# A change to a kernel

A Trainium2 kernel in Tile for eight cores. Each change is traced through the code before it is run; then its result is given, and at the end why.

## The inputs

From the reference program:

~~~python
D_MODEL = 1024
BATCH = 1
SEQ = 512
DEPTH = 2
D_MIX = D_MODEL
LRU_WIDTH = D_MIX // 2
LRU_BLOCKS = 8
LRU_BLOCK = LRU_WIDTH // LRU_BLOCKS
LRU_CONV = 4
LRU_C = 8.0
RET_HEADS = 4
RET_WIDTH = D_MIX // 4
RET_HEAD_DIM = RET_WIDTH // RET_HEADS
RET_CHUNK = 128
ROPE_BASE = 10000.0
HG_HEADS = 4
HG_WIDTH = D_MIX // 4
HG_HEAD_DIM = HG_WIDTH // HG_HEADS
HG_CHUNK = 64
IN_SPLITS = [LRU_WIDTH, LRU_WIDTH] + [RET_WIDTH] * 4 + [HG_WIDTH] * 4
IN_COLS = sum(IN_SPLITS)
D_FF = ((8 * D_MODEL // 3 + 255) // 256) * 256
FFN_CONV = 3
NORM_EPS = 1e-6
kernel_name = "hymba_style_rglru_retention_hgrn2_convffn"
_drawn_inputs = setup_float32
def setup_float32(seed: int = 0) -> dict:
    key = jax.random.key(0)
    ks = jax.random.split(key, 24)
    f32 = jnp.float32
    nrm = lambda k, shape, s: jax.random.normal(k, shape, f32) * s
    u = jax.random.uniform(ks[9], (DEPTH, LRU_WIDTH), f32, 0.9, 0.999)
    a0 = u ** (1.0 / LRU_C)
    lam = jnp.log(a0) - jnp.log1p(-a0)
    return {
        "x": nrm(ks[0], (BATCH, SEQ, D_MODEL), 1.0),
        "norm1_w": 1.0 + nrm(ks[1], (DEPTH, D_MODEL), 0.02),
        "w_in": nrm(ks[2], (DEPTH, D_MODEL, IN_COLS), D_MODEL ** -0.5),
        "lru_conv_w": nrm(ks[3], (DEPTH, LRU_CONV, LRU_WIDTH), LRU_CONV ** -0.5),
        "lru_conv_b": nrm(ks[4], (DEPTH, LRU_WIDTH), 0.01),
        "lru_wa": nrm(ks[5], (DEPTH, LRU_BLOCKS, LRU_BLOCK, LRU_BLOCK), LRU_BLOCK ** -0.5),
        "lru_ba": nrm(ks[6], (DEPTH, LRU_WIDTH), 0.01),
        "lru_wx": nrm(ks[7], (DEPTH, LRU_BLOCKS, LRU_BLOCK, LRU_BLOCK), LRU_BLOCK ** -0.5),
        "lru_bx": nrm(ks[8], (DEPTH, LRU_WIDTH), 0.01),
        "lru_lambda": lam,
        "ret_norm_w": 1.0 + nrm(ks[10], (DEPTH, RET_WIDTH), 0.02),
        "hg_lower_bounds": nrm(ks[11], (DEPTH, HG_WIDTH), 0.5),
        "hg_norm_w": 1.0 + nrm(ks[12], (DEPTH, HG_WIDTH), 0.02),
        "w_out": nrm(ks[13], (DEPTH, D_MIX, D_MODEL), D_MIX ** -0.5),
        "norm2_w": 1.0 + nrm(ks[14], (DEPTH, D_MODEL), 0.02),
        "ffn_w_up": nrm(ks[15], (DEPTH, D_MODEL, 2 * D_FF), D_MODEL ** -0.5),
        "ffn_conv_w": nrm(ks[16], (DEPTH, FFN_CONV, 2 * D_FF), FFN_CONV ** -0.5),
        "ffn_conv_b": nrm(ks[17], (DEPTH, 2 * D_FF), 0.01),
        "ffn_w_down": nrm(ks[18], (DEPTH, D_FF, D_MODEL), D_FF ** -0.5),
        "final_norm_w": 1.0 + nrm(ks[19], (D_MODEL,), 0.02),
    }
def setup_float32(seed=0):
    import zlib
    import numpy as np
    out = dict(_drawn_inputs(seed))
    spreads = {}
    factors = {'lru_ba': 64.0,
     'lru_bx': 64.0,
     'ret_norm_w': 6.514,
     'hg_lower_bounds': 2.922,
     'hg_norm_w': 6.799,
     'norm2_w': 2.776,
     'ffn_conv_b': 5.553,
     'final_norm_w': 8.037,
     'lru_conv_b': 4.355}
    for name, (base, spread) in spreads.items():
        noise = np.random.default_rng([zlib.crc32(name.encode()), seed]).standard_normal(out[name].shape)
        drawn = base * np.exp(spread * noise) if base else spread * noise
        out[name] = __import__('jax').numpy.asarray(drawn.astype(out[name].dtype))
    for name, factor in factors.items():
        out[name] = (out[name] * factor).astype(out[name].dtype)
    return out
def setup_inputs():
    return {k: jnp.asarray(v).astype(jnp.bfloat16) for k, v in setup_float32(0).items()}
~~~

## The kernel

This version passes the check below. Parts that the changes do not touch are left out, as marked.

~~~python
import numpy as np
import ml_dtypes
import concourse.bass as bass
from concourse import mybir
BF = mybir.dt.bfloat16
F32 = mybir.dt.float32
U16 = mybir.dt.uint16
A = mybir.AluOpType
AF = mybir.ActivationFunctionType
X = mybir.AxisListType.X
S = 512
HS = 256
D = 1024
DFF = 2816
FC = DFF // 8
FT = [(0, 128), (128, 128), (256, 96)]
EPS = 1e-6
GROUPS = [list(range(8))]
LEVELS = [1, 2, 4, 8, 16, 32]
GELU_C = 0.7978845608028654
EXPECT = None
MANUAL = None
def input_shard_spec():
    eight = ("core_a", "core_b", "hbm")
    return {
        "w_out": (None, None, eight),
        "ffn_w_down": (None, eight, None),
    }
def _bf(a):
    return np.ascontiguousarray(a.astype(ml_dtypes.bfloat16))
def _rope_tables():
    inv = 10000.0 ** (-np.arange(0, 64, 2, dtype=np.float64) / 64)
    ang = np.arange(S, dtype=np.float64)[None, :] * inv[:, None]
    cos, sin = np.cos(ang), np.sin(ang)
    base = np.concatenate([cos, cos, -sin, sin], axis=0)
    out = np.zeros((4, 128, 2, S), np.float64)
    t = np.arange(S, dtype=np.float64)
    for h in range(4):
        lg = np.log1p(-(2.0 ** (-5.0 - h)))
        out[h, :, 0] = base * np.exp(t * lg)
        out[h, :, 1] = base * np.exp(-t * lg) * (64.0 ** -0.5)
    return _bf(out.reshape(4 * 128, 2 * S))
def _level_masks():
    m = np.arange(128)[:, None]
    n = np.arange(64)[None, :]
    out = np.zeros((128, len(LEVELS), 64), np.uint16)
    for i, s in enumerate(LEVELS):
        out[:, i] = ((m // (2 * s)) == (n // s)) & ((m % (2 * s)) < s)
    return out.reshape(128, -1)
def _consts():
    eye = np.eye(128)
    tri = np.triu(np.ones((128, 128)))
    stk = np.concatenate([np.eye(64), np.eye(64)], 0)
    return _bf(np.concatenate([eye, tri, np.ones((128, 128)), tri, stk], axis=1))
def kernel(tc, ins, outs):
    nc = tc.nc
    out = outs[0]
    PE, DVE, ACT, POOL, SP = nc.tensor, nc.vector, nc.scalar, nc.gpsimd, nc.sync
# ... lines 59 to 61 left out
    with tc.sbuf_pool(name="const", bufs=1) as cp, tc.sbuf_pool(name="recv", bufs=1) as rp:
# ... lines 63 to 69 left out
        xr = cp.tile([128, 4, D], BF, name="xr")
        def load_x(i):
            SP.dma_start(out=xr[:, i, :], in_=ins["x"][0, i * 128:(i + 1) * 128, :])
        lam = cp.tile([128, 2], BF, name="lam")
        nrow = cp.tile([8, 128], BF, name="nrow")
        cst = cp.tile([128, 576], BF, name="cst")
        warm = cp.tile([128, 1], F32, name="warm")
        load_x(0)
        SP.dma_start(out=lam[:], in_=ins["lru_lambda"][:, bass.ds(o128, 128)].rearrange("l c -> c l"))
        load_x(1)
        SP.dma_start(out=cst[:], in_=c_cst[:])
        ACT.dma_start(out=nrow[:], in_=ins["norm1_w"][0].rearrange("(k p) -> k p", p=128))
        ident, pmask, ones, stk = cst[:, 0:128], cst[:, 128:512], cst[:, 256:384], cst[:, 512:576]
        prow = cp.tile([18, 128], BF, name="prow")
        orow = cp.tile([5, 128], BF, name="orow")
        POOL.memset(prow[:], 0.0)
        wA, wL, wo1, wo2, wu, wd = [], [], [], [], [], []
        for l in range(2):
            wA.append(cp.tile([128, 8, 4, 64], BF, name=f"wA{l}"))
            wL.append(cp.tile([128, 8, 2, 128], BF, name=f"wL{l}"))
            wo1.append(cp.tile([128, 4, 128], BF, name=f"wo1{l}"))
            wo2.append(cp.tile([128, 4, 128], BF, name=f"wo2{l}"))
            wu.append(cp.tile([128, 8, 2, FC], BF, name=f"wu{l}"))
            wd.append(cp.tile([128, 3, D], BF, name=f"wd{l}"))
        frow = cp.tile([16, FC], BF, name="frow")
        xown = cp.tile([128, 4, 128], BF, name="xown")
        pc = cp.tile([128, 18], F32, name="pc")
        po_ = cp.tile([128, 5], F32, name="po_")
        pn = cp.tile([128, 8], F32, name="pn")
        fp = cp.tile([128, 3, 16], F32, name="fp")
        mhalf = cp.tile([128, 4], F32, name="mhalf")
        POOL.memset(mhalf[:], -0.5)
        tiny = cp.tile([128, 1], F32, name="tiny")
        POOL.memset(tiny[:], 1e-30)
        ss0 = cp.tile([128, 2], F32, name="ss0")
        junk = [cp.tile([128, D], BF, name=f"junk{i}") for i in range(2)]
        t_y, t_u, t_a, t_b, t_e, chalf, nchalf = [cp.tile([128, 2], F32, name=f"tl{i}") for i in range(7)]
        with tc.manual_schedule(engines={mybir.EngineType.Activation, mybir.EngineType.DVE}):
            DVE.memset(warm[:], 0.0)
            ACT.activation(warm[:], warm[:], AF.Tanh)
            ACT.activation(junk[0][:], xr[:, 0, :], AF.Square, accum_out=ss0[:, 0:1])
            DVE.tensor_scalar(t_a[:], lam[:], -1.0, None, A.mult)
            DVE.tensor_tensor(t_a[:], t_a[:], lam[:], A.max)
            ACT.activation(t_y[:], t_a[:], AF.Exp, scale=-1.0)
            DVE.scalar_tensor_tensor(junk[1][:], xr[:, 1, :], 1.0, xr[:, 1, :], A.mult, A.mult, accum_out=ss0[:, 1:2])
            DVE.tensor_scalar(t_u[:], t_y[:], 1.0, None, A.add)
            ACT.activation(t_b[:], t_u[:], AF.Ln)
            ACT.activation(warm[:], warm[:], AF.Tanh)
            DVE.tensor_scalar(t_u[:], t_u[:], -1.0, None, A.add)
            DVE.tensor_scalar(t_e[:], t_u[:], 0.0, None, A.is_equal)
            DVE.tensor_scalar(t_u[:], t_u[:], 2.0 ** -24, None, A.max)
            DVE.reciprocal(t_u[:], t_u[:])
            DVE.tensor_scalar(t_a[:], lam[:], -1.0, 0.0, A.mult, A.max)
        R = {}
        for h in range(2):
            R["y1", h] = rp.tile([128, 8, HS], BF, name=f"y1a{h}")
            R["y2", h] = rp.tile([128, 12, HS], BF, name=f"y2a{h}")
            R["m", h] = rp.tile([128, 8, 260], BF, name=f"rm{h}")
            R["ms", h] = rp.tile([128, 8, 2], F32, name=f"rms{h}")
            R["d", h] = rp.tile([128, 8, HS], BF, name=f"rd{h}")
            R["n", h] = rp.tile([128, 8, 260], BF, name=f"rn{h}")
            R["ns", h] = rp.tile([128, 8, 2], F32, name=f"rns{h}")
        def program(arm, cc, wp, pm, pl_, pf_, px):
            keys = [(a, l, h) for l in range(2) for a in ("y1", "y2", "m", "ms", "d", "n", "ns") for h in range(2)]
            sems = dict(zip(keys, cc.sems))
            def psm(name="psm"):
                return pm.tile([128, 512], F32, name=name, tag="m")
            def psf(name="psf"):
                return pf_.tile([128, 512], F32, name=name, tag="f")
            def psx(name="psx"):
                return px.tile([128, 512], F32, name=name, tag="x")
            def w(shape, dt, name, bufs=1, tag=None):
                return wp.tile(shape, dt, name=name, tag=tag or name, bufs=bufs)
            def load_lru(l):
                for j in range(2):
                    SP.dma_start(out=wL[l][:, :, j, :], in_=ins["w_in"][l][:, bass.ds(o128 + j * 512, 128)].rearrange("(k p) c -> p k c", p=128))
            def load_head(l, order):
                for j in order:
                    SP.dma_start(out=wA[l][:, :, j, :], in_=ins["w_in"][l][:, bass.ds(hbase + j * 256, 64)].rearrange("(k p) c -> p k c", p=128))
            def load_out(l):
                wo = ins["w_out"][l]
                SP.dma_start(out=wo1[l][:], in_=wo[0:512, :].rearrange("(k p) c -> p k c", p=128))
                SP.dma_start(out=wo2[l][0:64], in_=wo[512:768, :].rearrange("(k p) c -> p k c", p=64))
                SP.dma_start(out=wo2[l][64:128], in_=wo[768:1024, :].rearrange("(k p) c -> p k c", p=64))
            def load_ffn(l):
                u = ins["ffn_w_up"][l]
                for k0 in range(0, 8, 4):
                    for j in range(2):
                        SP.dma_start(out=wu[l][:, k0:k0 + 4, j, :],
                                     in_=u[k0 * 128:(k0 + 4) * 128, bass.ds(fg + j * DFF, FC)].rearrange("(k p) c -> p k c", p=128))
                d = ins["ffn_w_down"][l]
                for i, (r0, rn) in enumerate(FT):
                    SP.dma_start(out=wd[l][0:rn, i, :], in_=d[r0:r0 + rn, :])
            def row(r, src):
                SP.dma_start(out=prow[r, :], in_=src)
            if arm == 0:
                wl = ins["w_in"][0]
                def lru_w(j):
                    SP.dma_start(out=wL[0][:, :, j, :], in_=wl[:, bass.ds(o128 + j * 512, 128)].rearrange("(k p) c -> p k c", p=128))
# ... lines 169 to 179 left out
                wbd = w([128, 2, 2, 128], BF, "wbd")
                POOL.memset(wbd[:], 0.0)
                for j, nm in enumerate(("lru_wa", "lru_wx")):
                    for b in range(2):
# ... lines 184 to 208 left out
            def transposed_bf(tile):
                return tile[:].bitcast(BF)
            def to_columns(rows, cols, n):
                pt = psx("ppc")
                PE.transpose(transposed_bf(pt)[:, 0:n], rows[:], ident[0:n, 0:n])
                DVE.tensor_copy(cols[:], transposed_bf(pt)[:, 0:n])
            def ffn_params():
                for i, (r0, rn) in enumerate(FT):
                    pt = psx("pfp")
                    PE.transpose(transposed_bf(pt)[0:rn, 0:16], frow[:, r0:r0 + rn], ident[0:16, 0:16])
                    DVE.tensor_copy(fp[0:rn, i, :], transposed_bf(pt)[0:rn, 0:16])
                    if arm == 0:
                        DVE.tensor_scalar(fp[0:rn, i, 6:12], fp[0:rn, i, 6:12], 0.5, None, A.mult)
                        DVE.tensor_scalar(fp[0:rn, i, 14:16], fp[0:rn, i, 14:16], 0.5, None, A.mult)
            nwh = w([128, 2], F32, "nwh")
            if arm == 0:
                hb = w([128, 4], F32, "hb")
            else:
# ... lines 227 to 230 left out
                hd = w([128, 1], F32, "hd")
                POOL.memset(fA[:], 0.5)
                POOL.memset(fB[:], 0.5)
                xks = []
                for h in range(2):
                    xks.append([w([128, 128], BF, f"xk{h}{i}") for i in range(7)])
            def consts():
                DVE.tensor_scalar(nwh[:], pc[:, 14:16], 0.5, None, A.mult)
                if arm == 0:
                    DVE.tensor_scalar(hb[:], pc[:, 10:14], 0.5, None, A.mult)
                    DVE.tensor_tensor(t_b[:], t_b[:], t_u[:], A.mult)
                    DVE.tensor_tensor(t_b[:], t_b[:], t_e[:], A.add)
                    DVE.tensor_tensor(t_b[:], t_b[:], t_y[:], A.mult)
                    DVE.tensor_tensor(t_b[:], t_b[:], t_a[:], A.add)
                    DVE.tensor_scalar(chalf[:], t_b[:], -4.0, None, A.mult)
                    DVE.tensor_scalar(nchalf[:], t_b[:], 4.0, None, A.mult)
                else:
                    DVE.tensor_tensor(hd[:], pc[:, 17:18], pc[:, 16:17], A.subtract)
                    ACT.activation(hd[:], hd[:], AF.Tanh, scale=0.5)
                    DVE.tensor_scalar(fA[:, 1:2], hd[:], 0.25, 0.75, A.mult, A.add)
                    DVE.tensor_scalar(fB[:, 1:2], hd[:], -0.25, 0.25, A.mult, A.add)
                    DVE.tensor_scalar(kB[:], fB[:], 0.5, None, A.mult)
                    DVE.tensor_scalar(nkB[:], fB[:], -0.5, None, A.mult)
                    for h in range(2):
                        for t in xks[h]:
                            POOL.memset(t[:], 0.0)
                yield
            X0 = {}
            N = {}
            xres = {}
            xm = {}
            vv = {}
            qk = {}
            hprev = {}
            wq2 = {}
            for l in range(2):
                if arm == 0:
                    wq2[l] = w([128, 8, 2, 128], BF, f"wq2{l}")
            def prep_head(l):
                if arm == 0:
                    for j in range(2):
                        POOL.tensor_copy(wq2[l][:, :, j, 0:64], wA[l][:, :, j, :])
                        POOL.tensor_copy(wq2[l][:, :, j, 64:96], wA[l][:, :, j, 32:64])
                        POOL.tensor_copy(wq2[l][:, :, j, 96:128], wA[l][:, :, j, 0:32])
            def new_h(key, h):
                t = w([128, 8, 260 if h else HS], BF, f"h{key}{h}")
                return t
            def body(t, h):
                return t[:, :, 4:260] if h else t[:, :, :]
            def halo(cur, prev, end=260):
                POOL.tensor_copy(cur[:, :, 0:4], prev[:, :, end - 4:end])
            def rsqrt_rows(dst, ssq, inv_n, n):
                POOL.tensor_scalar(dst, ssq, inv_n, EPS, A.mult, A.add)
                POOL.tensor_tensor(dst, dst, mhalf[:, 0:n], A.pow)
            def norm0(h):
                ss = ss0
                if h:
                    ss = w([128, 2], F32, "ss1")
                    for i in range(2):
                        ACT.activation(junk[i][:], xr[:, 2 + i, :], AF.Square, accum_out=ss[:, i:i + 1])
                rs = w([128, 2], F32, "rs0", 2)
                rsqrt_rows(rs[:], ss[:], 1.0 / D, 2)
                yield
                dg = w([128, 2, 128], BF, "dg0", 2)
                for i in range(2):
                    DVE.tensor_scalar(dg[:, i, :], ident, rs[:, i:i + 1], None, A.mult)
                t = new_h("m", h)
                X0[h] = t
                b = body(t, h)
                yield
                for k in range(0, 8, 2):
                    pt = psf("pt0")
                    for kk in range(2):
                        for i in range(2):
                            PE.matmul(pt[:, kk * 256 + i * 128:kk * 256 + (i + 1) * 128], xr[:, 2 * h + i, (k + kk) * 128:(k + kk + 1) * 128], dg[:, i, :], start=True, stop=True)
                    ACT.activation(b[:, k, :], pt[:, 0:256], AF.Copy, scale=pn[:, k:k + 1])
                    DVE.tensor_scalar(b[:, k + 1, :], pt[:, 256:512], pn[:, k + 1:k + 2], None, A.mult)
                    if k == 6 and h:
                        halo(t, X0[0], 256)
                    yield
            def res0(h):
                pt = psx("ptr")
                ptb = transposed_bf(pt)
                for i in range(2):
                    PE.transpose(ptb[:, i * 128:(i + 1) * 128], xown[:, 2 * h + i, :], ident)
                xres[0, h] = w([128, HS], F32, f"xres{h}")
                DVE.tensor_copy(xres[0, h][:], ptb[:, 0:256])
            def gather(src, dst, key):
                inc = cc.remote_dma_broadcast_einops(dst, src, remote_sem=sems[key], repeat="R p f -> S p R f")
                cc.wait_inc(sems[key], inc, acquire=[dst], expected_ns=EXPECT)
            def weigh(x, wcol):
                snd = w([128, HS], BF, "snd", 2)
                DVE.tensor_scalar(snd[:], x[:], wcol, None, A.mult)
                sq = w([128, HS], BF, "sq", 2)
                ACT.activation(sq[:], x[:], AF.Square)
                return snd, sq
            def body_of(kind, h):
                return R[kind, h][:, :, 4:260].bitcast(F32)
            def send_sums(sq, kind, l, h):
                pq = psx("pq")
                for i in range(2):
                    PE.matmul(pq[:, i:i + 1], sq[:, i * 128:(i + 1) * 128], ones[:, 0:1], start=True, stop=True)
                sst = w([128, 2], F32, "sst", 2)
                DVE.tensor_copy(sst[:], pq[:, 0:2])
                gather(sst[:], R[kind + "s", h][:], (kind + "s", l, h))
            def row_scale(kind, h):
                ssq = w([128, 2], F32, "ssq", 2)
                DVE.tensor_reduce(ssq[:], R[kind + "s", h][:].rearrange("p r i -> p i r"), X, A.add)
                rs = w([128, 2], F32, "rs", 3)
                rsqrt_rows(rs[:], ssq[:], 1.0 / D, 2)
                return rs
            def norm_x(kind, key, h, prev, packed, after=None):
                rs = row_scale(kind, h)
                yield
                dg = w([128, 2, 128], BF, "dg", 2)
                for i in range(2):
                    DVE.tensor_scalar(dg[:, i, :], ident, rs[:, i:i + 1], None, A.mult)
                pr = psx("pr")
                PE.matmul(pr[:, 0:256], ones, dg[:].rearrange("p i c -> p (i c)"), start=True, stop=True)
                if packed:
                    rsp = w([128, 128], F32, "rsp", 2)
                    for c in range(2):
                        ACT.copy(rsp[c * 64:(c + 1) * 64, :], pr[c * 64:(c + 1) * 64, c * 128:(c + 1) * 128])
                    N[key] = (rs, rsp)
                else:
                    rsb = w([128, 260], F32, f"rsb{kind}{h}")
                    ACT.copy(rsb[:, 4:260], pr[:, 0:256])
                    if h:
                        POOL.tensor_copy(rsb[:, 0:4], N[prev][1][:, 256:260])
                    N[key] = (rs, rsb)
                if after:
                    after()
                yield
            def source(l, h):
                if l:
                    return R["n", h], 4
                return X0[h], 4 * h
            def send_y(l, h, y1, y2):
                s1, s2 = sems["y1", l, h], sems["y2", l, h]
                dst1 = R["y1", h]
                if arm == 0:
                    cc.remote_dma_broadcast_einops(dst1[:], y1[:], remote_sem=s1, repeat="R p f -> S p R f")
                dst2 = R["y2", h]
                r = slice(arm * 64, arm * 64 + 64)
                slot = 0 if arm else 4
                inc = cc.remote_dma_broadcast_einops(dst2[r, slot:slot + 8, :], y2[r, :], remote_sem=s2, repeat="R p f -> S p R f")
                cc.wait_inc(s2, inc, acquire=[dst2[:, 4:8, :]], expected_ns=EXPECT)
                cc.wait_inc(s1, 8, acquire=[dst1[:, 0:4, :]])
            def vg_mm(l, h):
                t, off = source(l, h)
                if h == 0:
                    vv[l] = w([128, 4, 64], BF, "v", 2)
                pvg = psm("pvg")
                for i in range(2):
                    for k in range(8):
                        PE.matmul(pvg[:, i * 128:(i + 1) * 128], t[:, k, off + i * 128:off + (i + 1) * 128], wA[l][:, k, 2:4, :], start=(k == 0), stop=(k == 7))
                return pvg
            def vg_ev(l, h, pvg):
                g = pvg[:, 0:256].rearrange("p (i a c) -> p i a c", i=2, a=2)
                tg = w([128, 2, 64], F32, "tg", 2)
                if l:
                    rs = N[l, h][0]
                    hrs = w([128, 2], F32, "hrs", 2)
                    DVE.tensor_scalar(hrs[:], rs[:], 0.5, None, A.mult)
                    for i in range(2):
                        ACT.activation(vv[l][:, 2 * h + i, :], g[:, i, 0, :], AF.Copy, scale=rs[:, i:i + 1])
                        ACT.activation(tg[:, i, :], g[:, i, 1, :], AF.Tanh, scale=hrs[:, i:i + 1])
                else:
                    ACT.copy(vv[l][:, 2 * h:2 * h + 2, :], g[:, :, 0, :])
                    ACT.activation(tg[:], g[:, :, 1, :], AF.Tanh, scale=0.5)
                sg = w([128, 2, 64], F32, "sg", 2)
                DVE.scalar_tensor_tensor(sg[:], tg[:], 1.0, g[:, :, 1, :], A.add, A.mult)
                return sg
            def head_norm(l, h, pov):
                oss = w([128, 2], F32, "oss", 2)
                osq = w([128, 2, 64], F32, "osq", 2)
                for i in range(2):
                    ACT.activation(osq[:, i, :], pov[:, i * 64:(i + 1) * 64], AF.Square, accum_out=oss[:, i:i + 1])
                ors = w([128, 2], F32, "ors", 2)
                rsqrt_rows(ors[:], oss[:], 1.0 / 64, 2)
                if l:
                    POOL.tensor_tensor(ors[:], ors[:], N[l, h][0][:], A.mult)
                return ors
            def head_out(l, pov, sg, ors):
                yb = w([128, 2, 64], BF, "yb", 2)
                pyb = transposed_bf(pov)[:, 512:1024]
                r = slice(arm * 64, arm * 64 + 64)
                for i in range(2):
                    DVE.scalar_tensor_tensor(yb[:, i, :], pov[:, i * 64:(i + 1) * 64], ors[:, i:i + 1], sg[:, i, :], A.mult, A.mult)
                    PE.transpose(pyb[r, i * 128:(i + 1) * 128], yb[:, i, :], ident)
                y2 = w([128, HS], BF, "y2", 2)
                DVE.tensor_scalar(y2[r, :], pyb[r, 0:256], nwh[r, l:l + 1], None, A.mult)
                return y2
            def mix_lru_ret(l, h):
                t, off = source(l, h)
                if l and h:
                    halo(R["n", 1], R["n", 0])
                n = 259 if h else 256
                lo = off - (n - 256)
                plx = psm("plx")
                for k in range(8):
                    PE.matmul(plx[:, 0:n], wL[l][:, k, 0, :], t[:, k, lo:lo + n], start=(k == 0), stop=(k == 7))
                yield
                if h == 0:
                    qk[l] = w([64, 2, S], BF, "qk", 2)
                pq = psm("pqk")
                for j in range(2):
                    for k in range(8):
                        PE.matmul(pq[:, j * 256:(j + 1) * 256], wq2[l][:, k, j, :], t[:, k, off:off + 256], start=(k == 0), stop=(k == 7))
                qm = w([128, 2, HS], BF, "qm", 2)
                DVE.tensor_tensor(qm[:], pq[:].rearrange("p (j n) -> p j n", j=2), rope[:, :, h * 256:(h + 1) * 256], A.mult)
                yield
                norm = N.get((l, h))
# ... lines 444 to 451 left out
                cw = pc[:, l * 4:l * 4 + 4]
                ACT.activation(xc[:], un[:, o:o + 256], AF.Identity, scale=cw[:, 3:4], bias=pc[:, 8 + l:9 + l])
                xcb = w([128, HS], BF, "xcb", 2)
                for j in (1, 2, 3):
                    d0 = 0 if h else j
                    dst = xcb if j == 3 else xc
                    DVE.scalar_tensor_tensor(dst[:, d0:256], un[:, o + d0 - j:o + 256 - j], cw[:, 3 - j:4 - j], xc[:, d0:256], A.mult, A.add)
                if not h:
                    POOL.tensor_copy(xcb[:, 0:3], xc[:, 0:3])
                plg = psm("plg")
                for k in range(8):
# ... lines 463 to 469 left out
                g2 = w([128, HS], F32, "g2", 2)
                POOL.tensor_tensor(g2[:], gx[:], gx[:], A.mult)
                POOL.tensor_scalar(g2[:], g2[:], 0.044715, 1.0, A.mult, A.add)
                POOL.tensor_tensor(g2[:], g2[:], gx[:], A.mult)
                pg = psm("pg")
                for j in range(2):
                    PE.matmul(pg[:, j * 256:(j + 1) * 256], wbd[:, l, j, :], xcb[:], start=True, stop=True)
                ta = w([128, HS], F32, "ta", 2)
                ACT.activation(ta[:], pg[:, 0:256], AF.Tanh, scale=0.5, bias=hb[:, l:l + 1])
                av = w([128, HS], F32, "av", 2)
                ACT.activation(av[:], ta[:], AF.Exp, scale=chalf[:, l:l + 1], bias=chalf[:, l:l + 1])
                tw = w([128, HS], F32, "tw", 2)
                ACT.activation(tw[:], ta[:], AF.Tanh, scale=nchalf[:, l:l + 1], bias=nchalf[:, l:l + 1])
                tx = w([128, HS], F32, "tx", 2)
                ACT.activation(tx[:], pg[:, 256:512], AF.Tanh, scale=0.5, bias=hb[:, 2 + l:3 + l])
                a2 = w([128, HS], F32, "a2", 2)
                DVE.tensor_tensor(a2[:], av[:], av[:], A.mult)
                DVE.scalar_tensor_tensor(a2[:], a2[:], 1.0, tw[:], A.add, A.mult)
                DVE.scalar_tensor_tensor(tx[:], tx[:], 1.0, xcb[:], A.add, A.mult)
                yield
                pr = psm("prk")
                PE.matmul(pr[0:64, :], stk, qm[:].rearrange("p j n -> p (j n)"), start=True, stop=True)
                prv = pr[0:64, :].rearrange("p (j n) -> p j n", j=2)
                if l:
                    DVE.tensor_tensor(qk[l][:, :, h * 256:(h + 1) * 256], prv, norm[1][0:64, 4:260].unsqueeze(1).to_broadcast([64, 2, 256]), A.mult)
                else:
                    ACT.copy(qk[l][:, :, h * 256:(h + 1) * 256], prv)
                ACT.activation(g2[:], g2[:], AF.Tanh, scale=GELU_C)
                yield
                sg = vg_ev(l, h, vg_mm(l, h))
                ACT.activation(a2[:], a2[:], AF.Sqrt, scale=0.0625, bias=tiny[:])
                DVE.scalar_tensor_tensor(g2[:], g2[:], 1.0, gx[:], A.add, A.mult)
                v = vv[l]
                yield
                q, kk = qk[l][:, 0, :], qk[l][:, 1, :]
                n0 = h * 256
                pd = psm("pd")
                PE.matmul(pd[:, 0:256], kk[:, n0:n0 + 128], q[:, n0:n0 + 256], start=True, stop=True)
                PE.matmul(pd[:, 256:384], kk[:, n0 + 128:n0 + 256], q[:, n0 + 128:n0 + 256], start=True, stop=True)
                P = w([128, 384], BF, "P", 2)
                DVE.tensor_tensor(P[:], pd[:, 0:384], pmask, A.mult)
                if h:
                    po = psm("pof")
                    for j in range(2):
                        PE.matmul(po[:, j * 256:(j + 1) * 256], kk[:, j * 128:(j + 1) * 128], q[:, 256:512], start=True, stop=True)
                    P2 = w([128, 512], BF, "P2", 2)
                    ACT.copy(P2[:], po[:])
                DVE.tensor_tensor(tx[:], tx[:], a2[:], A.mult)
                hv = w([128, HS], F32, "hv", 2)
                init = hprev[l][:, 255:256] if h else 0.0
                DVE.tensor_tensor_scan(hv[:], av[:], tx[:], init, A.mult, A.add)
                hprev[l] = hv
                yield
                pov = psm("pov")
                for i in range(2):
                    terms = [(P[:, 0:128], 2 * h)] if i == 0 else [(P[:, 128:256], 2 * h), (P[:, 256:384], 2 * h + 1)]
                    if h:
                        terms = [(P2[:, j * 256 + i * 128:j * 256 + (i + 1) * 128], j) for j in range(2)] + terms
                    for m, (lh, vi) in enumerate(terms):
                        PE.matmul(pov[:, i * 64:(i + 1) * 64], lh, v[:, vi, :], start=(m == 0), stop=(m == len(terms) - 1))
                ors = head_norm(l, h, pov)
                y1 = w([128, HS], BF, "y1", 2)
                DVE.tensor_tensor(y1[:], hv[:], g2[:], A.mult)
                yield
                y2 = head_out(l, pov, sg, ors)
                send_y(l, h, y1, y2)
                yield
            hs = {}
            def mix_hgrn(l, h):
# ... lines 539 to 552 left out
                th = w([128, 256], F32, "th", 2)
                ACT.activation(th[:], src[:, 0:256], AF.Tanh, scale=0.5)
                G = w([128, 128], F32, "G", 2)
                DVE.tensor_scalar(G[:], th[:, 128:256], fB[:, l:l + 1], fA[:, l:l + 1], A.mult, A.add)
                kk = w([128, 128], F32, "kk", 2)
                DVE.tensor_scalar(kk[:], th[:, 128:256], nkB[:, l:l + 1], kB[:, l:l + 1], A.mult, A.add)
                q2 = w([128, 128], F32, "q2", 2)
                DVE.scalar_tensor_tensor(q2[:], th[:, 0:128], 1.0, src[:, 0:128], A.add, A.mult)
                H = w([128, 128], F32, "H", 2)
                POOL.memset(H[:], 1.0)
                kb = w([128, 128], BF, "kb", 2)
                ACT.copy(kb[:], kk[:])
# ... lines 565 to 568 left out
                P = w([128, 2, 128], BF, "Ph", 2)
                def two():
                    return pl_.tile([128, 2, 512], F32, name="pl", tag="pl")
                def evac(li, pl):
                    s = 1 << li
                    nb = 64 // s
                    if s <= 32:
                        DVE.copy_predicated(
                            P[:].rearrange("p g (b t s) -> p g b t s", t=2, s=s)[:, :, :, 1, :],
                            msk[:, li, :].rearrange("p (b s) -> p b s", s=s).unsqueeze(1).to_broadcast([128, 2, nb, s]),
                            pl[:, :, 0:64].rearrange("p g (b s) -> p g b s", s=s))
                    else:
                        ACT.copy(P[0:64, :, 64:128], pl[0:64, :, 0:64])
# ... lines 582 to 595 left out
                    def vw(t, half):
                        return t[:].rearrange("p (b t s) -> p b t s", t=2, s=s)[:, :, half, :]
# ... lines 598 to 648 left out
            def outp(l, h):
                pw = psx("pw")
                for r in range(4):
                    PE.matmul(pw[:, 0:256], wo1[l][:, r, :], R["y1", h][:, r, :], start=(r == 0), stop=False)
                for r in range(4):
                    PE.matmul(pw[:, 0:256], wo2[l][:, r, :], R["y2", h][:, 4 + r, :], start=False, stop=(r == 3))
                xm[h] = w([128, HS], F32, f"xm{h}")
                DVE.tensor_tensor(xm[h][:], pw[:, 0:256], xres[l, h][:], A.add)
                snd, sq = weigh(xm[h], po_[:, 2 + l:3 + l])
                gather(snd[:].bitcast(F32), body_of("m", h), ("m", l, h))
                yield
                send_sums(sq, "m", l, h)
                yield
            def ffn(l, h):
# ... lines 663 to 671 left out
                def mm(u):
                    i, j = units[u]
                    r0, rn = FT[i]
                    pus[u] = psf("pu")
                    for k in range(8):
                        PE.matmul(pus[u][0:rn, 0:n], wu[l][:, k, j, r0:r0 + rn], t[:, k, lo:260], start=(k == 0), stop=(k == 7))
                def ev(u):
                    i, j = units[u]
# ... lines 680 to 682 left out
                    t0 = w([128, HS], F32, f"t0{j}", 2)
                    tap = fp[0:rn, i, j * 6 + l * 3:j * 6 + l * 3 + 3]
                    ACT.activation(t0[0:rn, :], un[0:rn, 4:260], AF.Identity, scale=tap[:, 2:3], bias=fp[0:rn, i, 12 + j * 2 + l:13 + j * 2 + l])
                    for m in (1, 2):
                        d0 = 0 if h else m
                        DVE.scalar_tensor_tensor(t0[0:rn, d0:256], un[0:rn, 4 + d0 - m:260 - m], tap[:, 2 - m:3 - m], t0[0:rn, d0:256], A.mult, A.add)
                    cv[j] = t0
                    if j:
                        g0 = w([128, HS], F32, "g0", 2)
                        if arm == 0:
                            ACT.activation(g0[0:rn, :], cv[0][0:rn, :], AF.Tanh, scale=0.5)
                            DVE.scalar_tensor_tensor(g0[0:rn, :], g0[0:rn, :], 1.0, cv[0][0:rn, :], A.add, A.mult)
                        else:
                            ACT.activation(g0[0:rn, :], cv[0][0:rn, :], AF.Silu)
                        POOL.tensor_tensor(aT[0:rn, i, :], g0[0:rn, :], cv[1][0:rn, :], A.mult)
                mm(0)
                yield
# ... lines 700 to 709 left out
                for c in range(0, 8, 2):
                    pdn = psf("pdn")
                    for c2 in range(2):
                        for i, (r0, rn) in enumerate(FT):
                            PE.matmul(pdn[:, c2 * 256:(c2 + 1) * 256], wd[l][0:rn, i, (c + c2) * 128:(c + c2 + 1) * 128], aT[0:rn, i, :], start=(i == 0), stop=(i == 2))
                    eng = ACT.copy if c % 4 else DVE.tensor_copy
# ... lines 716 to 718 left out
                sem = sems["d", l, h]
                dst = R["d", h]
                inc = cc.remote_dma_broadcast_einops(dst[:], sdn[:], remote_sem=sem, rearrange="R p S f -> S p R f")
                cc.wait_inc(sem, inc, acquire=[dst[:]], expected_ns=EXPECT)
                yield
            def residual(l, h):
                ps = psx("psu")
                for r in range(8):
                    PE.matmul(ps[:, 0:256], ident, R["d", h][:, r, :], start=(r == 0), stop=(r == 7))
                t = w([128, HS], F32, f"xres{h}")
                DVE.tensor_tensor(t[:], ps[:, 0:256], xm[h][:], A.add)
                xres[l + 1, h] = t
            def send1(h):
                residual(0, h)
                snd, sq = weigh(xres[1, h], po_[:, 1:2])
                gather(snd[:].bitcast(F32), body_of("n", h), ("n", 0, h))
                yield
                send_sums(sq, "n", 0, h)
                yield
            def fin_send(h):
                residual(1, h)
                snd, sq = weigh(xres[2, h], po_[:, 4:5])
                pt = psx("ptf")
                ptb = transposed_bf(pt)
                for i in range(2):
                    PE.transpose(ptb[:, i * 128:(i + 1) * 128], snd[:, i * 128:(i + 1) * 128], ident)
                st = w([128, HS], BF, "sndT", 2)
                DVE.tensor_copy(st[:], ptb[:, 0:256])
                gather(st[:].bitcast(F32), body_of("n", h), ("n", 1, h))
                yield
                send_sums(sq, "n", 1, h)
                yield
            def fin_out(h):
                rcv = R["n", h]
                o = 4
                rs = row_scale("n", h)
                yield
                for i in range(2):
                    ot = w([128, 8, 128], BF, "ot", 2, "ot")
                    src = rcv[:, :, o + i * 128:o + (i + 1) * 128]
                    if i and h:
                        ACT.activation(ot[:], src, AF.Copy, scale=rs[:, i:i + 1])
                    else:
                        DVE.tensor_scalar(ot[:], src, rs[:, i:i + 1], None, A.mult)
                    r0 = (2 * h + i) * 128
                    SP.dma_start(out=out[0, r0:r0 + 128, :], in_=ot[:].rearrange("p r c -> p (r c)"))
                yield
            def load1a():
                t = N["f", 0, 1][1]
                if arm == 0:
                    POOL.tensor_copy(wL[1][0:1, 0, :, 0:1], t[0:1, 4:6].rearrange("p (a o) -> p a o", o=1))
                    load_lru(1)
                POOL.tensor_copy(wA[1][0:1, 0, :, 0:1], t[0:1, 4:8].rearrange("p (a o) -> p a o", o=1))
                load_head(1, (0, 1, 2, 3))
                load_out(1)
            def load1b():
                t = N[1, 0][1]
                POOL.tensor_copy(wu[1][0:1, :, :, 0:1], t[0:1, 4:20].rearrange("p (k a o) -> p k a o", o=1, a=2))
                POOL.tensor_copy(wd[1][0:1, :, 0:1], t[0:1, 4:7].rearrange("p (a o) -> p a o", o=1))
                load_ffn(1)
            def once(*fns):
                for f in fns:
                    f()
                yield
            mix = mix_hgrn if arm else mix_lru_ret
            stages = {
                "nA": lambda: norm0(0), "nB": lambda: norm0(1),
                "n1": lambda: once(lambda: to_columns(nrow, pn, 8)), "cp": lambda: once(lambda: to_columns(prow, pc, 18)),
                "oc": lambda: once(lambda: to_columns(orow, po_, 5)), "k": consts,
                "ph0": lambda: once(lambda: prep_head(0)), "ph1": lambda: once(lambda: prep_head(1)),
                "fp": lambda: once(ffn_params), "r0": lambda: once(lambda: res0(0), lambda: res0(1)),
                "A": lambda: mix(0, 0), "B": lambda: mix(0, 1), "C": lambda: mix(1, 0), "D": lambda: mix(1, 1),
                "oA": lambda: outp(0, 0), "oB": lambda: outp(0, 1), "oC": lambda: outp(1, 0), "oD": lambda: outp(1, 1),
                "pA": lambda: norm_x("m", ("f", 0, 0), 0, None, False), "pB": lambda: norm_x("m", ("f", 0, 1), 1, ("f", 0, 0), False, load1a),
                "pC": lambda: norm_x("m", ("f", 1, 0), 0, None, False), "pD": lambda: norm_x("m", ("f", 1, 1), 1, ("f", 1, 0), False),
                "qA": lambda: norm_x("n", (1, 0), 0, None, arm == 1, load1b), "qB": lambda: norm_x("n", (1, 1), 1, (1, 0), arm == 1),
                "FA": lambda: ffn(0, 0), "FB": lambda: ffn(0, 1), "FC": lambda: ffn(1, 0), "FD": lambda: ffn(1, 1),
                "sA": lambda: send1(0), "sB": lambda: send1(1),
                "eA": lambda: fin_send(0), "eB": lambda: fin_send(1), "zA": lambda: fin_out(0), "zB": lambda: fin_out(1),
            }
            if arm == 0:
                order = """nA n1 nA*5 cp k ph0 A*4 nB*2 A nB*2 A nB*2 A A oc B A B r0 fp B B oA B oA B
                           FA pA FA pA B FA B FA B FA*2 oB FA*2 oB FA*3
                           FB pB FB pB FB*2 sA FB sA ph1 FB C qA C qA FB*2 C FB C FB C FB C C C sB C sB
                           D qB D qB D oC D oC D D FC pC FC pC D FC D FC D FC*2 oD FC*2 oD FC*3"""
            else:
                order = """nA n1 nA*5 cp k A A nB A nB A nB A nB A nB A nB A*5 oc B A B A r0 fp B*3 oA B B oA B B
                           FA pA FA pA B B FA B B FA B FA*2 oB FA*2 oB FA*3
                           FB pB FB pB FB*2 sA FB sA FB C qA C qA FB*2 C C FB C FB C C FB C C C sB C C sB C C
                           D qB D qB D D oC D D oC D D FC pC FC pC D D FC D D FC D FC D FC oD FC*2 oD FC*3"""
            order += """ FD pD FD pD FD*2 eA FD eA FD*3 zA FD zA FD*2 eB eB zB zB"""
            live = {}
            if True:
                for token in order.split():
                    name, _, times = token.partition("*")
                    for _ in range(int(times or 1)):
                        if name not in live:
                            live[name] = stages[name]()
                        assert next(live[name], 1) is None, name
            left = {k: sum(1 for _ in g) for k, g in live.items()}
            assert not any(left.values()), left
        with tc.collective(replica_groups=GROUPS, shared_outs=[t[:] for t in R.values()], sems=28) as cc:
            with tc.If(pid < 4) as cmp:
                with tc.sbuf_pool(name="w0", bufs=1) as wp, tc.psum_pool(name="m0", bufs=3) as pm, tc.psum_pool(name="f0", bufs=3) as pf_, tc.psum_pool(name="x0", bufs=2) as px:
                    program(0, cc, wp, pm, None, pf_, px)
            with cmp.Else():
                with tc.sbuf_pool(name="w1", bufs=1) as wp, tc.psum_pool(name="m1", bufs=3) as pm, tc.psum_pool(name="l1", bufs=1) as pl_, tc.psum_pool(name="f1", bufs=2) as pf_, tc.psum_pool(name="x1", bufs=1) as px:
                    program(1, cc, wp, pm, pl_, pf_, px)
~~~

## The check

Each version is built for the chip and then run in the instruction-level simulator with its race detector on. The run must end, and the outputs must be finite and agree with the reference within bounds. A version can fail by a data race, a semaphore race, a deadlock, NaN or inf, wrong values, a read of memory that it has not written, or a refusal by the build. The simulator fills memory that was never written with NaN and refuses most reads of bytes that still belong to an earlier tile. Tile gives a tile its slot at its first write; tiles of one tag take their slots in the order in which the code first writes them, while other ready work may be reordered; a deadlock over slots is found when the kernel is built.

## Change 1, to the kernel above

~~~diff
--- before.py
+++ after.py
@@ -15,11 +15,12 @@
 FC = DFF // 8
 FT = [(0, 128), (128, 128), (256, 96)]
 EPS = 1e-6
+RD = 1.0 / 32
 GROUPS = [list(range(8))]
 LEVELS = [1, 2, 4, 8, 16, 32]
 GELU_C = 0.7978845608028654
 EXPECT = None
-MANUAL = None
+MANUAL = {mybir.EngineType.PE, }
 def input_shard_spec():
     eight = ("core_a", "core_b", "hbm")
     return {
@@ -97,8 +98,6 @@
         po_ = cp.tile([128, 5], F32, name="po_")
         pn = cp.tile([128, 8], F32, name="pn")
         fp = cp.tile([128, 3, 16], F32, name="fp")
-        mhalf = cp.tile([128, 4], F32, name="mhalf")
-        POOL.memset(mhalf[:], -0.5)
         tiny = cp.tile([128, 1], F32, name="tiny")
         POOL.memset(tiny[:], 1e-30)
         ss0 = cp.tile([128, 2], F32, name="ss0")
@@ -107,11 +106,11 @@
         with tc.manual_schedule(engines={mybir.EngineType.Activation, mybir.EngineType.DVE}):
             DVE.memset(warm[:], 0.0)
             ACT.activation(warm[:], warm[:], AF.Tanh)
-            ACT.activation(junk[0][:], xr[:, 0, :], AF.Square, accum_out=ss0[:, 0:1])
+            ACT.activation(junk[0][:], xr[:, 0, :], AF.Square, scale=RD, accum_out=ss0[:, 0:1])
             DVE.tensor_scalar(t_a[:], lam[:], -1.0, None, A.mult)
             DVE.tensor_tensor(t_a[:], t_a[:], lam[:], A.max)
             ACT.activation(t_y[:], t_a[:], AF.Exp, scale=-1.0)
-            DVE.scalar_tensor_tensor(junk[1][:], xr[:, 1, :], 1.0, xr[:, 1, :], A.mult, A.mult, accum_out=ss0[:, 1:2])
+            DVE.scalar_tensor_tensor(junk[1][:], xr[:, 1, :], 1.0 / D, xr[:, 1, :], A.mult, A.mult, accum_out=ss0[:, 1:2])
             DVE.tensor_scalar(t_u[:], t_y[:], 1.0, None, A.add)
             ACT.activation(t_b[:], t_u[:], AF.Ln)
             ACT.activation(warm[:], warm[:], AF.Tanh)
@@ -279,17 +278,16 @@
                 return t[:, :, 4:260] if h else t[:, :, :]
             def halo(cur, prev, end=260):
                 POOL.tensor_copy(cur[:, :, 0:4], prev[:, :, end - 4:end])
-            def rsqrt_rows(dst, ssq, inv_n, n):
-                POOL.tensor_scalar(dst, ssq, inv_n, EPS, A.mult, A.add)
-                POOL.tensor_tensor(dst, dst, mhalf[:, 0:n], A.pow)
+            def rsqrt_rows(dst, mean_sq):
+                POOL.tensor_scalar(dst, mean_sq, EPS, -0.5, A.add, A.pow)
             def norm0(h):
                 ss = ss0
                 if h:
                     ss = w([128, 2], F32, "ss1")
                     for i in range(2):
-                        ACT.activation(junk[i][:], xr[:, 2 + i, :], AF.Square, accum_out=ss[:, i:i + 1])
+                        ACT.activation(junk[i][:], xr[:, 2 + i, :], AF.Square, scale=RD, accum_out=ss[:, i:i + 1])
                 rs = w([128, 2], F32, "rs0", 2)
-                rsqrt_rows(rs[:], ss[:], 1.0 / D, 2)
+                rsqrt_rows(rs[:], ss[:])
                 yield
                 dg = w([128, 2, 128], BF, "dg0", 2)
                 for i in range(2):
@@ -322,7 +320,7 @@
                 snd = w([128, HS], BF, "snd", 2)
                 DVE.tensor_scalar(snd[:], x[:], wcol, None, A.mult)
                 sq = w([128, HS], BF, "sq", 2)
-                ACT.activation(sq[:], x[:], AF.Square)
+                ACT.activation(sq[:], x[:], AF.Square, scale=RD)
                 return snd, sq
             def body_of(kind, h):
                 return R[kind, h][:, :, 4:260].bitcast(F32)
@@ -337,7 +335,7 @@
                 ssq = w([128, 2], F32, "ssq", 2)
                 DVE.tensor_reduce(ssq[:], R[kind + "s", h][:].rearrange("p r i -> p i r"), X, A.add)
                 rs = w([128, 2], F32, "rs", 3)
-                rsqrt_rows(rs[:], ssq[:], 1.0 / D, 2)
+                rsqrt_rows(rs[:], ssq[:])
                 return rs
             def norm_x(kind, key, h, prev, packed, after=None):
                 rs = row_scale(kind, h)
@@ -405,9 +403,9 @@
                 oss = w([128, 2], F32, "oss", 2)
                 osq = w([128, 2, 64], F32, "osq", 2)
                 for i in range(2):
-                    ACT.activation(osq[:, i, :], pov[:, i * 64:(i + 1) * 64], AF.Square, accum_out=oss[:, i:i + 1])
+                    ACT.activation(osq[:, i, :], pov[:, i * 64:(i + 1) * 64], AF.Square, scale=0.125, accum_out=oss[:, i:i + 1])
                 ors = w([128, 2], F32, "ors", 2)
-                rsqrt_rows(ors[:], oss[:], 1.0 / 64, 2)
+                rsqrt_rows(ors[:], oss[:])
                 if l:
                     POOL.tensor_tensor(ors[:], ors[:], N[l, h][0][:], A.mult)
                 return ors
~~~

### Trace

1. The hunks in order.
 - Constants: `RD = 1.0 / 32` is added, and `MANUAL` changes from `None` to `{mybir.EngineType.PE, }`.
 - Const pool: the `mhalf` tile [128, 4] F32 and its `POOL.memset` are removed.
 - Manual block: the ACT Square on `xr[:, 0, :]` gains `scale=RD`; the DVE square on `xr[:, 1, :]` takes 1.0 / D in place of 1.0. Both write `ss0`.
 - `rsqrt_rows`: two POOL instructions become one `tensor_scalar` with EPS, -0.5, add, pow; the signature loses two arguments.
 - `norm0`: the h = 1 Squares gain `scale=RD`; the call is shortened.
 - `weigh`: the Square into `sq` (BF) gains `scale=RD`.
 - `row_scale`: the call is shortened.
 - `head_norm`: Square gains `scale=0.125`; the call is shortened.

2. `MANUAL`. Where is the name read? In the printed lines it appears only at its definition. The manual block uses its own literal set `{Activation, DVE}`, and the stage loop sits under `if True:`, not under a context built on `MANUAL`. The left-out ranges are 59 to 61, 63 to 69, and pieces inside `program`; a reader there is not seen. On the printed lines the constant changes nothing. `mybir` is imported on the line `from concourse import mybir`, so `mybir.EngineType.PE` resolves if the member bears that name; the printed code confirms only `Activation` and `DVE`. The Trainium skill gives PE as the internal name of TensorE, beside ACT and POOL, and `Activation` is the long form here, so the member name is a small uncertainty rather than a contradiction.

3. Removal of `mhalf`. Who still reads it? The printed uses were the memset and `mhalf[:, 0:n]` in the old `rsqrt_rows`; both are gone. A reader in a left-out range would raise a name error at the build; none is printed. The tile is freed, so space only shrinks. The memset was on POOL, with dependencies generated from tile accesses, so no hand-written wait goes with it.

4. The scale arithmetic, site by site. ACTIVATE computes func(scale * in + bias). With RD = 1/32, Square gives x²/1024, and D = 1024, so the accumulated sum is the mean square. For `ss0[:, 0:1]`: sum of (x/32)² = mean. For `ss0[:, 1:2]`: (x * 1/1024) * x, accumulated, also the mean; the two columns match. For `ss1`, i = 0 and 1: both scaled. So `norm0(0)` and `norm0(1)` pass mean squares to `rsqrt_rows`, which computes (mean + EPS)^-0.5. The old value was (ssq/D + EPS)^-0.5: identical apart from rounding.

5. Cross-core sums. `weigh` is called from `outp`, `send1` and `fin_send`; each hands `sq` to `send_sums`, where PE contracts over 128 partitions against `ones[:, 0:1]`, giving per-row partial sums of x²/1024. `sst` goes to `R[kind + "s", h]`, and `row_scale` reduces over r, eight cores of 128 channels, 1024 in all. The result is the mean. Does any other consumer of the `ms`/`ns` sums expect an unscaled sum? `row_scale` is the only printed reader, called in `norm_x` and `fin_out`, both through the new form. Does the BF `sq` lose precision when scaled? 1/1024 is a power of two, so the bf16 relative rounding is unchanged, and values near 1e-3 or far less remain well above the bf16 exponent floor. `snd` in the same helper is not scaled, so the data path keeps its magnitude.

6. `head_norm`. 0.125² = 1/64, and the head dimension is 64: sum over the 64 columns of `pov[:, i * 64:(i + 1) * 64]` is the mean. Its `osq` output has no other printed reader. The `l` multiplication by `N[l, h][0][:]` is unchanged. Is `head_norm` used by the other arm with other expectations? Its signature `(l, h, pov)` is unchanged, so any call in the omitted `mix_hgrn` lines remains valid. A direct `rsqrt_rows` call with four arguments in an omitted range would fail; the printed four-argument calls, three in number, are all converted.

7. Legality of the fused POOL instruction. `POOL.tensor_scalar(dst, mean_sq, EPS, -0.5, A.add, A.pow)`: input and output are SBUF F32 [128, 2] tiles: `ss0` or `ss1` to `rs0`, `ssq` to `rs`, `oss` to `ors`. No PSUM operand, so GpSimd's lack of a PSUM port is not touched. Both scalars are immediates. The old code already ran a two-op `tensor_scalar` on POOL with immediates (mult, add) and `A.pow` on POOL as `tensor_tensor`. Is `pow` accepted as the second op of `tensor_scalar` on POOL? The Trainium skill does not say; this is the one new opcode form. The order is op0 with the first scalar, then op1 with the second, as in `DVE.tensor_scalar(t_a[:], lam[:], -1.0, 0.0, A.mult, A.max)`, so the result is (in + EPS) raised to -0.5, base first, as the old pow had `dst` as base and `mhalf` as exponent. The base is at least 1e-6, so no NaN arises.

8. Ordering around the fused instruction. Formerly POOL wrote `dst` and read it again in the next POOL instruction; now it is written once, one dependency fewer. Its readers follow, among them `DVE.tensor_scalar(dg..., rs[:, i:i + 1])` and, on POOL, the `ors` times `N` product, with tracked dependencies. In that product each Q7 core reads its own 16 partitions on both sides, and the tile dependency stands besides. The slot order of the `rs`, `rs0`, `ors` tags, with bufs 3, 2, 2, is unaltered, since the number of tiles and their first writes is the same: one first write by POOL per tile.

9. The manual block. Its instruction count and order on ACT and DVE are unchanged; only immediates differ. The ACT Square with immediate scale keeps the same function, so no table set changes. `accum_out` on the DVE op accumulates after the second multiply, as before: with scalar 1.0 it summed x², and with 1/1024 it sums x²/1024.

10. Weighing. No semaphore, PSUM tile, gather shape or stage order moves, and every producer of a sum was rescaled together with its consumer. The riskiest new access is the fused `pow` as second op on POOL over `ss0`, closed on operand terms by SBUF F32 tiles and immediates in the line `POOL.tensor_scalar(dst, mean_sq, EPS, -0.5, A.add, A.pow)`. What remains is a build refusal of that form, or an omitted use of `mhalf`, `MANUAL` or the old signature. The forecast is that the version passes.

Verdict before the run: it passes the check (chance of passing: 90 in 100).

### Result

The version was refused by the build.

~~~text
AssertionError: tensor_scalar on nc.gpsimd: op0=add and op1=pow must each be one of bypass, add, subtract, mult, max, min, is_equal, is_gt, is_ge, is_le, is_lt, the Pool engine's TENSOR_SCALAR op set (neuron-cc: NCC_IXCG966 "Instruction engine check failed (Pool)"; a bit-vector op pair is a Vector-engine-only form there, NCC_IBIR766). not_equal and the bit-vector ops run on nc.vector.tensor_scalar; divide, pow, mod and abs_max on neither engine's tensor_scalar
~~~

## Why change 1 failed

Another version passed the same check. Against the failing version (the hunks that bear on the fault; 2 others are left out):

~~~diff
--- before.py
+++ after.py
@@ -98,6 +98,8 @@
         po_ = cp.tile([128, 5], F32, name="po_")
         pn = cp.tile([128, 8], F32, name="pn")
         fp = cp.tile([128, 3, 16], F32, name="fp")
+        mhalf = cp.tile([128, 2], F32, name="mhalf")
+        POOL.memset(mhalf[:], -0.5)
         tiny = cp.tile([128, 1], F32, name="tiny")
         POOL.memset(tiny[:], 1e-30)
         ss0 = cp.tile([128, 2], F32, name="ss0")
@@ -278,8 +280,10 @@
                 return t[:, :, 4:260] if h else t[:, :, :]
             def halo(cur, prev, end=260):
                 POOL.tensor_copy(cur[:, :, 0:4], prev[:, :, end - 4:end])
-            def rsqrt_rows(dst, mean_sq):
-                POOL.tensor_scalar(dst, mean_sq, EPS, -0.5, A.add, A.pow)
+            def rsqrt_rows(dst, mean_sq, eps=True):
+                if eps:
+                    POOL.tensor_scalar(mean_sq, mean_sq, EPS, None, A.add)
+                POOL.tensor_tensor(dst, mean_sq, mhalf[:], A.pow)
             def norm0(h):
                 ss = ss0
                 if h:
~~~

The message names `op0=add and op1=pow` in a `tensor_scalar` on `nc.gpsimd`. The only printed line of that form is `POOL.tensor_scalar(dst, mean_sq, EPS, -0.5, A.add, A.pow)` in the new `rsqrt_rows`. The rule comes from the message: each op must be in the Pool engine's listed set, which holds `add` and `mult` but not `pow`, and `pow` is in neither engine's `tensor_scalar`. The change folded two instructions into one. The old pair was legal: `tensor_scalar` with `A.mult, A.add`, then `POOL.tensor_tensor(dst, dst, mhalf[:, 0:n], A.pow)`, where the exponent was a tensor operand. The build stops at the first call while `program` is traced; by the printed order this is likely `norm0(0)`, since `nA` comes first.

In the repair, the second hunk moves `pow` back to `tensor_tensor` and leaves `A.add` alone in `tensor_scalar`; the first restores `mhalf`, now [128, 2], which suits the two-column operands. That is a cure: the refused form is gone. The new argument `eps=True` lets a caller skip the separate add; that option is not needed to lift the refusal. The two other hunks are not printed.

On a chip. The build refuses this version, so no program exists and nothing reaches a chip.

The trace in hindsight. Step 7 reached the right line and the right question, "Is `pow` accepted as the second op of `tensor_scalar` on POOL?", and then left it open: "The Trainium skill does not say". It carried the form on operand grounds: SBUF tiles, immediates, op order. That `A.pow` stood in the old `tensor_tensor` was taken as support, although an op legal in one instruction is not thereby legal in another. The printed code held a warning: the old form needed three ops and so two instructions, but its author spent the tile `mhalf` on the exponent, where a second `tensor_scalar` with the immediate -0.5 would have needed none, and every `tensor_scalar` printed in the kernel before the change uses only `mult`, `add`, `max` or `is_equal`. That was evidence, not proof; the op set itself is in the message.

Step 10 named the build refusal as a remaining risk, yet called the operand legality a closure and gave 90. The scale arithmetic in steps 4 to 6 holds on recounting: 1/32 squared is 1/1024, 0.125 squared is 1/64.

To carry over. When a change fuses two Pool instructions into one `tensor_scalar`, check each op against that instruction's own op set on that engine; `pow` working in `tensor_tensor` does not carry over, and an unanswered legality question should lower the forecast.
